# A change to a kernel

A Trainium2 kernel in Tile for eight cores. Each change is traced through the code before it is run; then its result is given, and at the end why.

## The inputs

From the reference program:

~~~python
D_MODEL = 1024
BATCH = 1
SEQ = 256
DEPTH = 2
CHUNK = 64
Q_BLOCK = 128
ROPE_BASE = 10000.0
EPS = 1e-6
MLA_HEADS = 8
MLA_NOPE = 64
MLA_ROPE = 32
MLA_V = 64
MLA_Q_LORA = 256
MLA_KV_LORA = 128
FOX_HEADS = 8
FOX_DIM = 64
RET_HEADS = 4
RET_QK = 256
RET_V = 512
N_GROUPS = 4
EXPERTS_PER_GROUP = 8
N_EXPERTS = N_GROUPS * EXPERTS_PER_GROUP
TOP_K = 2
D_EXPERT = 512
MOE_BLOCK = 128
N_EVEN = (DEPTH + 1) // 2
N_ODD = DEPTH // 2
EVEN_IN = MLA_Q_LORA + MLA_KV_LORA + MLA_ROPE + 3 * FOX_HEADS * FOX_DIM + FOX_HEADS
EVEN_MIX = MLA_HEADS * MLA_V + FOX_HEADS * FOX_DIM
ODD_IN = 2 * RET_HEADS * RET_QK + 2 * RET_HEADS * RET_V
ODD_MIX = RET_HEADS * RET_V
kernel_name = 'hybrid_mla_fox_retention_hmoe'
_drawn_inputs = setup_float32
def setup_float32(seed: int = 0) -> dict:
    key = jax.random.key(0)
    ks = jax.random.split(key, 24)
    nrm = lambda k, shape, fan_in: jax.random.normal(k, shape, jnp.float32) * (fan_in ** -0.5)
    gain = lambda k, shape: 1.0 + 0.02 * jax.random.normal(k, shape, jnp.float32)
    return {
        'x': jax.random.normal(ks[0], (BATCH, SEQ, D_MODEL), jnp.float32),
        'ln_mix_e': gain(ks[1], (N_EVEN, D_MODEL)),
        'w_in_e': nrm(ks[2], (N_EVEN, D_MODEL, EVEN_IN), D_MODEL),
        'ln_q_e': gain(ks[3], (N_EVEN, MLA_Q_LORA)),
        'w_uq_e': nrm(ks[4], (N_EVEN, MLA_Q_LORA, MLA_HEADS * (MLA_NOPE + MLA_ROPE)), MLA_Q_LORA),
        'ln_kv_e': gain(ks[5], (N_EVEN, MLA_KV_LORA)),
        'w_ukv_e': nrm(ks[6], (N_EVEN, MLA_KV_LORA, MLA_HEADS * (MLA_NOPE + MLA_V)), MLA_KV_LORA),
        'b_f_e': 3.0 + 0.5 * jax.random.normal(ks[7], (N_EVEN, FOX_HEADS), jnp.float32),
        'w_out_e': nrm(ks[8], (N_EVEN, EVEN_MIX, D_MODEL), EVEN_MIX),
        'ln_mix_o': gain(ks[9], (N_ODD, D_MODEL)),
        'w_in_o': nrm(ks[10], (N_ODD, D_MODEL, ODD_IN), D_MODEL),
        'w_out_o': nrm(ks[11], (N_ODD, ODD_MIX, D_MODEL), ODD_MIX),
        'ln_ffn': gain(ks[12], (DEPTH, D_MODEL)),
        'w_rg': nrm(ks[13], (DEPTH, D_MODEL, N_GROUPS), D_MODEL),
        'b_rg': 0.01 * jax.random.normal(ks[14], (DEPTH, N_GROUPS), jnp.float32),
        'w_re': nrm(ks[15], (DEPTH, D_MODEL, N_EXPERTS), D_MODEL),
        'b_re': 0.01 * jax.random.normal(ks[16], (DEPTH, N_EXPERTS), jnp.float32),
        'w_gate': nrm(ks[17], (DEPTH, N_EXPERTS, D_MODEL, D_EXPERT), D_MODEL),
        'w_up': nrm(ks[18], (DEPTH, N_EXPERTS, D_MODEL, D_EXPERT), D_MODEL),
        'w_down': nrm(ks[19], (DEPTH, N_EXPERTS, D_EXPERT, D_MODEL), D_EXPERT),
        'ln_f': gain(ks[20], (D_MODEL,)),
    }
def setup_float32(seed=0):
    import zlib
    import numpy as np
    out = dict(_drawn_inputs(seed))
    spreads = {}
    factors = {'ln_q_e': 3.503, 'ln_f': 8.715, 'b_rg': 3.245, 'b_re': 3.544}
    for name, (base, spread) in spreads.items():
        noise = np.random.default_rng([zlib.crc32(name.encode()), seed]).standard_normal(out[name].shape)
        drawn = base * np.exp(spread * noise) if base else spread * noise
        out[name] = __import__('jax').numpy.asarray(drawn.astype(out[name].dtype))
    for name, factor in factors.items():
        out[name] = (out[name] * factor).astype(out[name].dtype)
    return out
def setup_inputs():
    return {k: jnp.asarray(v).astype(jnp.bfloat16) for k, v in setup_float32(0).items()}
~~~

## The kernel

This version passes the check below. Parts that the changes do not touch are left out, as marked.

~~~python
import numpy as np
import concourse.bass as bass
from concourse import mybir
BF = mybir.dt.bfloat16
F32 = mybir.dt.float32
I32 = mybir.dt.int32
ALU = mybir.AluOpType
ACT = mybir.ActivationFunctionType
AX = mybir.AxisListType
GROUPS = [list(range(8))]
EPS = 1e-6
NEG = -1e30
C = 32
LIMIT = C
DEPTH = 3
def input_shard_spec():
    e = (None, ("core_a", "core_b", "hbm"), None, None)
    return {"w_gate": e, "w_up": e, "w_down": e}
def _const_tables():
    p = np.arange(128)
    f = {}
    f["ident"] = np.eye(128)
# ... lines 23 to 30 left out
    co, si = np.tile(np.cos(ang), (2, 1)), np.tile(np.sin(ang), (2, 1))
# ... lines 32 to 45 left out
BF_NAMES = ["ident", "upper", "chunkmask", "causal", "stackI", "pair"]
def kernel(tc, ins, outs):
# ... lines 48 to 61 left out
    ):
        TAGS = {
            "xin": "m0", "wq1": "m0", "xg": "m1", "wk1": "m1", "xgl": "m2", "sqj": "m2", "wv1": "m2", "wc": "m3", "wg1": "m3",
            "hv": "m4", "ag1": "m5", "Ys": "m5", "XT": "m4", "wqkv": "m6", "wo1": "m6",
            "c32": "hallt", "hall": "hallt", "cn": "m4", "X2": "m4", "Ys2": "m5", "sg2": "f0", "P2": "f1", "Pw2": "f2", "hid2": "f3", "PwT2": "h3", "ml": "f0", "xf0": "f0", "xf1": "f1", "xf2": "f2", "xf3": "f3", "tCq": "f0", "qa": "f1", "tSq": "f1", "kc": "f2", "tCk": "f2", "sq2": "f3", "tSk": "f3", "fall": "m4",
            "roq": "g0", "k32": "g0", "q32": "g1", "rok": "g1", "z": "g2", "og": "g2", "za": "g3", "sqo": "g3",
            "cum": "g4", "v1": "g4", "onef": "g5", "ST": "g5", "fin": "g6", "hf32": "g6",
            "wout": "h0", "sgl": "h0", "P0": "h1", "P1": "h2", "PT0": "h3", "PT1": "h4",
        }
        def T(shape, dt, name):
            return sb.tile(shape, dt, name=name, tag=TAGS.get(name, name))
        def bank(dt=F32):
            return pp.tile([128, 512] if dt == F32 else [128, 1024], dt, name="bank", tag="bank")
        xin = T([128, 2, 1024], BF, "xin")
# ... lines 76 to 78 left out
        bfc = T([128, 5, 128], BF, "bfc")
        w_in = ins["w_in_e"][0].rearrange("(p k) n -> p k n", k=8)
        wc = T([128, 8, 416], BF, "wc")
        wqkv = T([128, 8, 3, 64], BF, "wqkv")
        wf8 = T([128, 8, 8], BF, "wf8")
        wuq = T([128, 2, 96], BF, "wuq")
        wukv = T([128, 128], BF, "wukv")
        bfb = T([66, 1], BF, "bfb")
        mlat = T([128, 3, 256], F32, "mlat")
        wout = T([128, 1024], BF, "wout")
        x_own = T([32, 1024], BF, "x_own")
# ... lines 90 to 103 left out
        ident = identt[:]
# ... lines 105 to 108 left out
        def after(d, name):
            tc.add_manual_dep(d.ins, name, mybir.DependencyInfo(mybir.DependencyClass.Sync, mybir.DependencyReason.DATA),
                              reason="order of the bulk loads")
        small = []
        def bulk(out, in_, gate=None):
            d = ld(out=out, in_=in_)
            if len(bulk_log) >= DEPTH:
                after(d, bulk_log[-DEPTH].ins.name)
            if gate is not None:
                after(d, gate.ins.name)
            bulk_log.append(d)
            for o, i in small[:3]:
                ld(out=o, in_=i)
            del small[:3]
        def load_in(t, src, gate=None):
            v = src.rearrange("(p k) n -> p k n", k=8)
            for j in range(2):
                bulk(t[:, 4 * j:4 * j + 4, :], v[:, 4 * j:4 * j + 4, :], gate)
        def load_g(l, e, gate=None):
            wg = wp.tile([128, 8, 512], BF, name="wg", tag="wg")
            load_in(wg, ins["w_gate"][l, e], gate)
            return wg
        def load_u(l, e, gate=None):
            wu = wp.tile([128, 8, 512], BF, name="wu", tag="wu")
            load_in(wu, ins["w_up"][l, e], gate)
            return wu
        def load_gu(l, e, gate=None):
            return load_g(l, e, gate), load_u(l, e, gate)
        def load_dn(l, e, gate=None):
            wd = wp.tile([128, 4, 1024], BF, name="wd", tag="wd")
            v = ins["w_down"][l, e].rearrange("(k p) n -> p k n", p=128)
            for j in range(2):
                bulk(wd[:, 2 * j:2 * j + 2, :], v[:, 2 * j:2 * j + 2, :], gate)
            return wd
# ... lines 143 to 165 left out
        def act(out, in_, func, **kw):
            d = nc.scalar.activation(out, in_, func, **kw)
            tc.add_manual_dep(d.ins, act_state["set"].name, order, reason="table set")
            act_state["last"] = d
            return d
        def act_set(i):
            ins_ = mybir.InstLoadActFuncSet(act_func_set_id=i, name=nc.get_next_instruction_name(),
                                            engine=mybir.EngineType.Activation)
            nc.scalar.add_instruction(ins_)
            if act_state["last"] is not None:
                tc.add_manual_dep(ins_, act_state["last"].ins.name, order, reason="table set")
            act_state["set"] = ins_
# ... lines 178 to 180 left out
        ones = T([128, 128], BF, "ones")
# ... lines 182 to 186 left out
        onef = T([66, 256], F32, "onef")
# ... lines 188 to 196 left out
        lnF = T([128, 43], F32, "lnF")
        wkp = T([128, 8, 64], BF, "wkp")
# ... lines 199 to 201 left out
        wf64 = T([128, 8, 64], BF, "wf64")
# ... lines 203 to 205 left out
        bfp = T([66, 1], F32, "bfp")
        nc.gpsimd.tensor_copy(bfp[0:2, :], bfb[0:2, :])
        wuq2 = T([128, 2, 2, 128], BF, "wuq2")
# ... lines 209 to 217 left out
        nc.gpsimd.tensor_copy(wr[:], wr_bf[:])
        def rsqrt(out, in_, scale=1.0):
            act(out, in_, ACT.Ln, bias=eps_t[0:out.shape[0], :], scale=scale)
            act(out, out, ACT.Exp, scale=-0.5)
        mm = nc.tensor.matmul
        pw = bank()
        for _ in range(24):
            mm(pw[:, 0:128], ones[:], ones[:], start=True, stop=True)
        xgh = T([128, 8, 256], BF, "xg")
        ms = T([128, 2], F32, "ms")
        rsc = T([128, 2], F32, "rsc")
        ec = T([128, 2], F32, "ec")
        sqj = T([128, 1024], BF, "sqj")
        xfs = []
        for tt in range(2):
            pt = bank(BF)
            for k in range(8):
                nc.tensor.transpose(pt[:, k * 128:(k + 1) * 128], xin[:, tt, :].rearrange("p (q k) -> p k q", k=8)[:, k, :], ident)
            for j in range(2):
                xf = T([128, 4, 128], F32, "xf%d" % (2 * tt + j))
                nc.vector.tensor_tensor(xf[:], pt[:, j * 512:(j + 1) * 512].rearrange("p (k t) -> p k t", k=4),
                                        lnT[:, 4 * j:4 * j + 4].unsqueeze(2).to_broadcast([128, 4, 128]), op=ALU.mult)
                nc.scalar.copy(xgh[:, 4 * j:4 * j + 4, tt * 128:(tt + 1) * 128], xf[:])
                xfs.append((tt, j, xf))
        for tt in range(2):
            nc.scalar.activation(sqj[:], xin[:, tt, :], ACT.Square, scale=1.0 / 32, accum_out=ms[:, tt:tt + 1])
        rsqrt(rsc[:], ms[:])
        xgl = T([128, 8, 256], BF, "xgl")
        for tt, j, xf in xfs:
            sl = (slice(None), slice(4 * j, 4 * j + 4), slice(tt * 128, (tt + 1) * 128))
            nc.vector.tensor_tensor(xgl[sl], xf[:], xgh[sl], op=ALU.subtract)
        nc.vector.tensor_scalar(ec[:], ms[:], EPS, EPS, op0=ALU.add, op1=ALU.mult)
        dgf = T([128, 2, 2, 128], F32, "dgf")
        for tt in range(2):
            nc.vector.tensor_scalar(dgf[:, 0, tt, :], identf[:], rsc[:, tt:tt + 1], None, op0=ALU.mult)
            nc.vector.tensor_scalar(dgf[:, 1, tt, :], identf[:], ec[:, tt:tt + 1], None, op0=ALU.mult)
        xhl = (xgh, xgl)
        pkv = bank()
        pqs = [bank(), bank()]
        pX = bank()
        pY = bank()
        def mm_X():
            for k in range(8):
                for j in range(2):
                    mm(pX[64 * j:64 * j + 64, 0:256], wqkv[:, k, j, :], xgh[:, k, :], start=k == 0, stop=k == 7, skip_group_check=True)
        def mm_Y(i):
            for k in range(8):
                for j, w in enumerate((wf64, wkp)):
                    mm(pY[64 * j:64 * j + 64, 0:256], w[:, k, :], xhl[i][:, k, :], start=i == 0 and k == 0, stop=i == 1 and k == 7,
                       skip_group_check=True)
        def mm_kv(i):
            for k in range(8):
                mm(pkv[:, 0:256], wc[:, k, 256:384], xhl[i][:, k, :], start=i == 0 and k == 0, stop=i == 1 and k == 7,
                   skip_group_check=True)
        def mm_q(i, m):
            for k in range(8):
                mm(pqs[m][:, 0:256], wc[:, k, m * 128:(m + 1) * 128], xhl[i][:, k, :], start=i == 0 and k == 0,
                   stop=i == 1 and k == 7, skip_group_check=True)
        prow = bank()
        pm2 = bank()
        mm_q(0, 0)
        mm_q(0, 1)
        mm_kv(0)
        for j in range(2):
            for tt in range(2):
                mm(prow[:, j * 256 + tt * 128:j * 256 + (tt + 1) * 128], onesf[:], dgf[:, j, tt, :], start=True, stop=True)
        rs = T([128, 512], F32, "rs")
        nc.vector.tensor_copy(rs[:], prow[:])
        rsb = rs[:, 0:256]
        epsx = rs[:, 256:512]
        mm_kv(1)
        mm_q(1, 0)
        mm_q(1, 1)
        sq2 = T([128, 3, 256], BF, "sq2")
        ones256 = T([128, 128], BF, "ones256")
        nc.gpsimd.memset(ones256[:], 1.0 / 256)
        ones128 = T([128, 128], BF, "ones128")
        nc.gpsimd.memset(ones128[:], 1.0 / 128)
        nc.gpsimd.tensor_copy(lnF[:, 40:43], lnT[:, 40:43])
        ml = T([128, 2, 256], F32, "ml")
        c32 = T([128, 3, 256], F32, "c32")
        cn = T([128, 2, 3, 256], BF, "cn")
        nc.scalar.activation(sq2[:, 2, :], pkv[:, 0:256], ACT.Square)
        for m in range(2):
            nc.scalar.activation(sq2[:, m, :], pqs[m][:, 0:256], ACT.Square)
        mm_Y(0)
        mm(pm2[:, 256:512], ones128[:], sq2[:, 2, :], start=True, stop=True, skip_group_check=True)
        for m in range(2):
            mm(pm2[:, 0:256], ones256[:], sq2[:, m, :], start=m == 0, stop=m == 1, skip_group_check=True)
        mm_Y(1)
        for mi in (1, 0):
            nc.vector.tensor_tensor(ml[:, mi, :], pm2[:, mi * 256:(mi + 1) * 256], epsx, op=ALU.add)
            act(ml[:, mi, :], ml[:, mi, :], ACT.Ln)
            act(ml[:, mi, :], ml[:, mi, :], ACT.Exp, scale=-0.5)
        for j, src, mi in ((2, pkv[:, 0:256], 1), (0, pqs[0][:, 0:256], 0), (1, pqs[1][:, 0:256], 0)):
            nc.vector.scalar_tensor_tensor(c32[:, j, :], src, lnF[:, 40 + j:41 + j], ml[:, mi, :], op0=ALU.mult, op1=ALU.mult)
            nc.scalar.copy(cn[:, 0, j, :], c32[:, j, :])
            nc.vector.tensor_tensor(cn[:, 1, j, :], c32[:, j, :], cn[:, 0, j, :], op=ALU.subtract)
        mm_X()
        pvf = prow
        for tt in range(2):
            for k in range(8):
                mm(pvf[:, tt * 64:(tt + 1) * 64], xgh[:, k, tt * 128:(tt + 1) * 128], wqkv[:, k, 2, :], start=k == 0, stop=k == 7,
                   skip_group_check=True)
        xres = T([128, 8, 32], F32, "xres")
        pxo = bank()
        for k in range(8):
            mm(pxo[:, k * 32:(k + 1) * 32], x_own[:].rearrange("p (q k) -> p k q", k=8)[:, k, :], ident[0:32, 0:32], start=True, stop=True)
# ... lines 326 to 329 left out
        crow = T([66, 256], BF, "crow")
        zz, zb, cu = z[0:2, :], za[0:2, :], cum[0:2, :]
        nc.vector.tensor_tensor(zz, pY[0:2, 0:256], rs[0:2, 0:256], op=ALU.mult)
        nc.vector.tensor_scalar(zz, zz, bfp[0:2, :], None, op0=ALU.add)
        nc.scalar.activation(zb, zz, ACT.Abs)
        act(zb, zb, ACT.Exp, scale=-1.0)
        act(zb, zb, ACT.Ln, bias=1.0)
        nc.vector.scalar_tensor_tensor(zz, zz, 0.0, zb, op0=ALU.min, op1=ALU.subtract)
        nc.vector.tensor_tensor_scan(cu, onef[0:2, :], zz, 0.0, op0=ALU.mult, op1=ALU.add)
        nc.vector.tensor_copy(cumt[0:2, :], cu)
        nc.vector.scalar_tensor_tensor(crow[0:2, :], cumt[0:2, :], nm[0:2, :], cu, op0=ALU.mult, op1=ALU.add)
        qfT = T([64, 256], BF, "qfT")
        kfT = T([64, 256], BF, "kfT")
        nc.vector.scalar_tensor_tensor(qfT[:], pX[0:64, 0:256], 0.125, rs[0:64, 0:256], op0=ALU.mult, op1=ALU.mult)
        nc.vector.tensor_tensor(kfT[:], pX[64:128, 0:256], rs[64:128, 0:256], op=ALU.mult)
        vf = T([128, 2, 64], BF, "vf")
        for tt in range(2):
            nc.vector.tensor_scalar(vf[:, tt, :], pvf[:, tt * 64:(tt + 1) * 64], rsc[:, tt:tt + 1], None, op0=ALU.mult)
        kT = T([128, 2, 256], BF, "kT")
        qT = T([128, 2, 256], BF, "qT")
        k32 = T([128, 256], F32, "k32")
        q32 = T([128, 256], F32, "q32")
        kc = T([128, 256], F32, "kc")
        nc.gpsimd.tensor_tensor(kc[64:128, :], mlat[64:128, 2, :], rs[64:128, 0:256], op=ALU.mult)
        nc.vector.tensor_tensor(k32[64:128, :], pY[64:128, 0:256], kc[64:128, :], op=ALU.mult)
        pk = bank()
        for i in range(2):
            mm(pk[0:64, 0:256], wukv[:, 0:64], cn[:, i, 2, :], start=i == 0, stop=i == 1)
        pva = pk
        for tt in range(2):
            mm(pva[:, 256 + tt * 64:256 + (tt + 1) * 64], cn[:, 0, 2, tt * 128:(tt + 1) * 128], wukv[:, 64:128], start=True, stop=True)
        pq2 = bank()
        for j in range(2):
            for m in range(2):
                for i in range(2):
                    mm(pq2[:, j * 256:(j + 1) * 256], wuq2[:, j, m, :], cn[:, i, m, :], start=m == 0 and i == 0, stop=m == 1 and i == 1)
        nc.scalar.copy(k32[0:64, :], pk[0:64, 0:256])
        va = T([128, 2, 64], BF, "va")
        nc.scalar.copy(va[:], pva[:, 256:384].rearrange("p (t d) -> p t d", t=2))
        nc.scalar.copy(kT[:, 0, :], k32[:])
        nc.gpsimd.tensor_tensor(kT[:, 1, :], k32[:], kT[:, 0, :], op=ALU.subtract)
        qa = T([128, 2, 256], F32, "qa")
        nc.vector.tensor_tensor(qa[:], pq2[:].rearrange("p (j t) -> p j t", j=2), mlat[:, 0:2, :], op=ALU.mult)
        nc.vector.tensor_tensor(q32[:], qa[:, 0, :], qa[:, 1, :], op=ALU.add)
        nc.scalar.copy(qT[:, 0, :], q32[:])
        nc.vector.tensor_tensor(qT[:, 1, :], q32[:], qT[:, 0, :], op=ALU.subtract)
        nc.vector.tensor_copy(xres[:].rearrange("p k t -> p (k t)"), pxo[:, 0:256])
# ... lines 377 to 382 left out
        for a, (qk, vv, mask) in enumerate(kinds):
# ... lines 384 to 392 left out
            P = T([128, 384], BF, "P%d" % a)
# ... lines 394 to 405 left out
        for a, (qk, vv, mask) in enumerate(kinds):
            P, dgs = soft[a]
            pT = bank()
            PT = T([128, 384], BF, "PT%d" % a)
# ... lines 410 to 426 left out
        def load_wino(name, off, gate):
            wino_l[name] = T([128, 8, 256], BF, name)
            bulk(wino_l[name][:], wino[:, :, off], gate)
            return wino_l[name]
        ysend = T([128, 2, 1026], BF, "ysend")
        yrecv = T([128, 2, 1026], BF, "yrecv")
        def evac_y(banks, add=False):
            for i, (tt, n, pb) in enumerate(banks):
                dst = ysend[:, tt, 0:1024].rearrange("p (k q) -> p k q", k=8)[:, :, 64 * n:64 * n + 64]
                src = pb[:].rearrange("p (q k) -> p k q", k=8)
                if add:
                    nc.vector.tensor_tensor(dst, src, dst, op=ALU.add)
                elif i % 2 == 0:
                    nc.vector.tensor_copy(dst, src)
                else:
                    nc.scalar.copy(dst, src)
        trig = []
        def exchange(w):
            with tc.collective(replica_groups=GROUPS, shared_outs=[yrecv[:]], sems=1) as cc:
                (r,) = cc.sems
                inc = cc.remote_dma_broadcast_einops(
                    yrecv[:, :, 0:w], ysend[:, :, 0:w], remote_sem=r, rearrange="R (S t) a f -> S (R t) a f")
                trig.append(cc.last_trigger)
                cc.wait_inc(r, inc, acquire=[yrecv[:]])
        def reduce_y(fold):
            pr = bank()
            for k in range(8):
                for a in range(2):
                    mm(pr[:, k * 32 + 16 * a:k * 32 + 16 * a + 16], yrecv[:, a, k * 128:(k + 1) * 128], fold[a],
                       start=True, stop=True, skip_group_check=True)
            return pr
        def warm(n, lhsT, rhs):
            pj = bank()
            for _ in range(n):
                mm(pj[0:lhsT.shape[-1], 0:rhs.shape[-1]], lhsT, rhs, start=True, stop=True)
        def allgather(buf, src, **pat):
            with tc.collective(replica_groups=GROUPS, shared_outs=[buf[:]], sems=1) as cc:
                (r,) = cc.sems
                inc = cc.remote_dma_broadcast_einops(buf[:], src, remote_sem=r, **pat)
                trig.append(cc.last_trigger)
                cc.wait_inc(r, inc, acquire=[buf[:]])
        nsq = T([128, 8, 32], BF, "nsq")
# ... lines 469 to 472 left out
        def add_residual(fold=plain_fold):
            pr = reduce_y(fold)
            nc.vector.tensor_tensor(xres[:], pr[:, 0:256].rearrange("p (k t) -> p k t", k=8), xres[:], op=ALU.add)
        def norm_own(g0, out):
            nc.scalar.activation(nsq[:], xres[:], ACT.Square)
            nc.vector.tensor_tensor(xgn[:], xres[:], lnT[:, g0:g0 + 8].unsqueeze(2).to_broadcast([128, 8, 32]), op=ALU.mult)
            pn = bank()
            for k in range(8):
                mm(pn[:, 0:32], ones1k[:], nsq[:, k, :], start=k == 0, stop=k == 7)
            rsqrt(rsn[:], pn[:, 0:32])
            nc.vector.tensor_tensor(out, xgn[:], rsn[:].unsqueeze(1).to_broadcast([128, 8, 32]), op=ALU.mult)
        xgb = T([128, 8, 32], BF, "xgb")
        hsend = T([32, 1056], BF, "hsend")
        hall = T([128, 2, 1056], BF, "hall")
        brb = T([32, 2, 36], F32, "brb")
        pbr = bank()
        mm(pbr[0:32, 0:72], ones[0:1, 0:32], br[:].rearrange("p l n -> p (l n)"), start=True, stop=True)
        nc.vector.tensor_copy(brb[:].rearrange("p l n -> p (l n)"), pbr[0:32, 0:72])
        def moe(l, gu, dn, after_ag):
# ... lines 492 to 503 left out
            for k in range(8):
                nc.tensor.transpose(ph[0:32, k * 128:(k + 1) * 128], xgb[:, k, :], ident)
            L = T([32, 36], F32, "L")
            s8 = T([32, 8], F32, "s8")
# ... lines 508 to 525 left out
            nc.scalar.activation(hsend[:, 512:1024], ph[0:32, 512:1024], ACT.Copy, scale=rq)
            act(ee[:], emf, ACT.Exp, bias=s8[:, 2:3])
            nc.vector.scalar_tensor_tensor(ee[:], emf, m8[:, 1:2], ee[:], op0=ALU.is_ge, op1=ALU.mult, accum_out=s8[:, 3:4])
            nc.vector.reciprocal(s8[:, 5:6], s8[:, 3:4])
# ... lines 530 to 548 left out
            def moe_round(rd):
                P = T([128, 8, C], BF, "Pm")
# ... lines 551 to 557 left out
                XT = T([128, 8, 128], BF, "XT")
# ... lines 559 to 597 left out
                for mh in range(2):
                    for n in range(2):
                        for m in (2 * mh, 2 * mh + 1):
                            for e in range(4):
                                mm(pyb[n][32 * e:32 * e + 32, :], hid[:, e, m, :], dn[e][:, m, n * 512:(n + 1) * 512],
                                   start=m == 0, stop=m == 3, skip_group_check=True)
                for n in range(2):
                    nc.vector.tensor_copy(Ys[:, n * 512:n * 512 + 256], pyb[n][:, 0:256])
                    nc.scalar.copy(Ys[:, n * 512 + 256:n * 512 + 512], pyb[n][:, 256:512])
# ... lines 607 to 665 left out
        yb = []
        for tt in range(2):
# ... lines 668 to 677 left out
        def rest1():
            t1 = trig[-1]
            dn0.append(load_dn(0, 3, t1))
            load_wino("wq1", bass.ds(head * 256, 256), t1)
            load_wino("wk1", bass.ds(head * 256 + 1024, 256), t1)
            load_wino("wv1", bass.ds(pid * 256 + 2048, 256), t1)
            load_wino("wg1", bass.ds(pid * 256 + 4096, 256), t1)
            bulk(wo1[:], ins["w_out_o"][0][bass.ds(pid * 256, 256), :].rearrange("(k p) n -> p k n", p=128), t1)
            bulk(rett[:], ret_blob[:, :, :], t1)
            bulk(decay[:], dec_blob[bass.ds(head, 1), :, :].rearrange("a p n -> p (a n)"), t1)
        wo1 = T([128, 2, 1024], BF, "wo1")
        rett = T([128, 2, 256], F32, "rett")
        cosr, sinr = rett[:, 0, :], rett[:, 1, :]
        decay = T([128, 384], F32, "decay")
        moe(0, gu0, dn0, rest1)
        wq1, wk1, wv1, wg1 = (wino_l[n] for n in ("wq1", "wk1", "wv1", "wg1"))
        wg10 = load_g(1, 0, trig[-1])
        add_residual()
# ... lines 696 to 700 left out
        gu1 = [(wg10, load_u(1, 0, trig[-1]))] + [load_gu(1, e, trig[-1]) for e in range(1, 3)]
        warm(6, h1[:, 7, :], wq1[:, 0:2, :].rearrange("p k n -> p (k n)"))
        hv = T([128, 8, 256], BF, "hv")
        agv = ag1[:].rearrange("p r (k a t) -> p k a r t", k=8, a=2)
# ... lines 705 to 708 left out
        for nm_, w in (("q", wq1), ("k", wk1)):
# ... lines 710 to 720 left out
            nc.gpsimd.tensor_tensor(ro[:, 1, :], tS[:, 0, :], tC[:, 1, :], op=ALU.add)
            rot.append(ro)
        v1 = T([128, 2, 256], BF, "v1")
        for tt in range(2):
            pv_ = bank()
            for k in range(8):
                mm(pv_[:, 0:256], hv[:, k, tt * 128:(tt + 1) * 128], wv1[:, k, :], start=k == 0, stop=k == 7)
            nc.scalar.copy(v1[:, tt, :], pv_[:, 0:256])
# ... lines 729 to 732 left out
        sgl = T([128, 2, 256], F32, "sgl")
        act(sgl[:], psg[:].rearrange("p (m t) -> p m t", m=2), ACT.Silu)
        act_set(6)
        ro_q, ro_k = rot
        pS = bank()
        for m in range(2):
            mm(pS[:, 0:256], ro_k[:, m, 0:128], ro_q[:, m, :], start=m == 0, stop=m == 1)
        for m in range(2):
            mm(pS[:, 256:384], ro_k[:, m, 128:256], ro_q[:, m, 128:256], start=m == 0, stop=m == 1)
        ST = T([128, 384], BF, "ST")
        nc.vector.tensor_tensor(ST[:], pS[:, 0:384], decay[:], op=ALU.mult)
        po1 = bank()
        for mv in range(2):
            dst = po1[:, mv * 256:(mv + 1) * 256]
            mm(dst, v1[:, 0, mv * 128:(mv + 1) * 128], ST[:, 0:256], start=True, stop=False, skip_group_check=True)
            mm(dst[:, 128:256], v1[:, 1, mv * 128:(mv + 1) * 128], ST[:, 256:384], start=False, stop=True, skip_group_check=True)
        po1v = po1[:].rearrange("p (m t) -> p m t", m=2)
        sqo = T([128, 2, 256], BF, "sqo")
        nc.scalar.activation(sqo[:], po1v, ACT.Square)
        og = T([128, 2, 256], BF, "og")
        nc.vector.tensor_tensor(og[:], po1v, sgl[:], op=ALU.mult)
        pno = bank()
        for tt in range(2):
# ... lines 756 to 758 left out
        nc.vector.tensor_copy(ysend[:, :, 1024:1025], pnv)
        nc.vector.tensor_tensor(ysend[:, :, 1025:1026], pnv, ysend[:, :, 1024:1025], op=ALU.subtract)
        yb = []
        for tt in range(2):
            for n in range(2):
                pb = bank()
                for m in range(2):
                    mm(pb[:], og[:, m, tt * 128:(tt + 1) * 128], wo1[:, m, n * 512:(n + 1) * 512], start=m == 0, stop=m == 1)
                yb.append((tt, n, pb))
        evac_y(yb)
        exchange(1026)
        gu1.append(load_gu(1, 3, trig[-1]))
        warm(5, ysend[:, 1, 896:1024], ysend[:, 1, 0:512])
        dn1 = []
        pss = bank()
# ... lines 774 to 781 left out
        def rest3():
            for e in range(4):
                dn1.append(load_dn(1, e, trig[-1]))
        moe(1, gu1, dn1, rest3)
        add_residual()
        fin = T([128, 8, 32], BF, "fin")
        norm_own(32, fin[:])
        fb = T([32, 1024], BF, "fb")
# ... lines 790 to 799 left out
        fall = T([128, 2, 1024], BF, "fall")
# ... lines 801 to 804 left out
~~~

## The check

Each version is built for the chip and then run in the instruction-level simulator with its race detector on. The run must end, and the outputs must be finite and agree with the reference within bounds. A version can fail by a data race, a semaphore race, a deadlock, NaN or inf, wrong values, a read of memory that it has not written, or a refusal by the build. The simulator fills memory that was never written with NaN and refuses most reads of bytes that still belong to an earlier tile. Tile gives a tile its slot at its first write; tiles of one tag take their slots in the order in which the code first writes them, while other ready work may be reordered; a deadlock over slots is found when the kernel is built.

## Change 1, to the kernel above

~~~diff
--- before.py
+++ after.py
@@ -63,7 +63,8 @@
         TAGS = {
             "xin": "m0", "wq1": "m0", "xg": "m1", "wk1": "m1", "xgl": "m2", "sqj": "m2", "wv1": "m2", "wc": "m3", "wg1": "m3",
             "hv": "m4", "ag1": "m5", "Ys": "m5", "XT": "m4", "wqkv": "m6", "wo1": "m6",
-            "c32": "hallt", "hall": "hallt", "cn": "m4", "X2": "m4", "Ys2": "m5", "sg2": "f0", "P2": "f1", "Pw2": "f2", "hid2": "f3", "PwT2": "h3", "ml": "f0", "xf0": "f0", "xf1": "f1", "xf2": "f2", "xf3": "f3", "tCq": "f0", "qa": "f1", "tSq": "f1", "kc": "f2", "tCk": "f2", "sq2": "f3", "tSk": "f3", "fall": "m4",
+            "c32": "hallt", "hall": "hallt", "cn": "m4", "X2": "m4", "Ys2": "m5", "sg2": "f0", "P2": "f1", "Pw2": "f2", "hid2": "f3", "PwT2": "h3", "mlat": "rettm", "rett": "rettm", "rs": "rsd", "decay": "rsd", "x_own": "xofb", "fb": "xofb", "dgf": "hsd", "hsend": "hsd",
+            "sg00": "wf64", "sg01": "wkp", "sg10": "wuq2", "ml": "f0", "xf0": "f0", "xf1": "f1", "xf2": "f2", "xf3": "f3", "tCq": "f0", "qa": "f1", "tSq": "f1", "kc": "f2", "tCk": "f2", "sq2": "f3", "tSk": "f3", "fall": "m4",
             "roq": "g0", "k32": "g0", "q32": "g1", "rok": "g1", "z": "g2", "og": "g2", "za": "g3", "sqo": "g3",
             "cum": "g4", "v1": "g4", "onef": "g5", "ST": "g5", "fin": "g6", "hf32": "g6",
             "wout": "h0", "sgl": "h0", "P0": "h1", "P1": "h2", "PT0": "h3", "PT1": "h4",
@@ -125,7 +126,7 @@
             for j in range(2):
                 bulk(t[:, 4 * j:4 * j + 4, :], v[:, 4 * j:4 * j + 4, :], gate)
         def load_g(l, e, gate=None):
-            wg = wp.tile([128, 8, 512], BF, name="wg", tag="wg")
+            wg = wp.tile([128, 8, 512], BF, name="wg", tag="wg", bufs=5)
             load_in(wg, ins["w_gate"][l, e], gate)
             return wg
         def load_u(l, e, gate=None):
@@ -221,31 +222,34 @@
             act(out, out, ACT.Exp, scale=-0.5)
         mm = nc.tensor.matmul
         pw = bank()
-        for _ in range(24):
+        for _ in range(22):
             mm(pw[:, 0:128], ones[:], ones[:], start=True, stop=True)
         xgh = T([128, 8, 256], BF, "xg")
+        xgl = T([128, 8, 256], BF, "xgl")
         ms = T([128, 2], F32, "ms")
         rsc = T([128, 2], F32, "rsc")
         ec = T([128, 2], F32, "ec")
         sqj = T([128, 1024], BF, "sqj")
         xfs = []
-        for tt in range(2):
-            pt = bank(BF)
-            for k in range(8):
-                nc.tensor.transpose(pt[:, k * 128:(k + 1) * 128], xin[:, tt, :].rearrange("p (q k) -> p k q", k=8)[:, k, :], ident)
-            for j in range(2):
+        for j in range(2):
+            for tt in range(2):
+                pt = bank(BF)
+                for k in range(4):
+                    nc.tensor.transpose(pt[:, k * 128:(k + 1) * 128],
+                                        xin[:, tt, :].rearrange("p (q k) -> p k q", k=8)[:, 4 * j + k, :], ident)
                 xf = T([128, 4, 128], F32, "xf%d" % (2 * tt + j))
-                nc.vector.tensor_tensor(xf[:], pt[:, j * 512:(j + 1) * 512].rearrange("p (k t) -> p k t", k=4),
+                sl = (slice(None), slice(4 * j, 4 * j + 4), slice(tt * 128, (tt + 1) * 128))
+                nc.vector.tensor_tensor(xf[:], pt[:, 0:512].rearrange("p (k t) -> p k t", k=4),
                                         lnT[:, 4 * j:4 * j + 4].unsqueeze(2).to_broadcast([128, 4, 128]), op=ALU.mult)
-                nc.scalar.copy(xgh[:, 4 * j:4 * j + 4, tt * 128:(tt + 1) * 128], xf[:])
-                xfs.append((tt, j, xf))
+                nc.scalar.copy(xgh[sl], xf[:])
+                xfs.append((sl, xf))
+        for _ in range(12):
+            mm(pw[:, 0:128], ones[:], ones[:], start=True, stop=True)
+        for sl, xf in xfs:
+            nc.vector.tensor_tensor(xgl[sl], xf[:], xgh[sl], op=ALU.subtract)
         for tt in range(2):
             nc.scalar.activation(sqj[:], xin[:, tt, :], ACT.Square, scale=1.0 / 32, accum_out=ms[:, tt:tt + 1])
         rsqrt(rsc[:], ms[:])
-        xgl = T([128, 8, 256], BF, "xgl")
-        for tt, j, xf in xfs:
-            sl = (slice(None), slice(4 * j, 4 * j + 4), slice(tt * 128, (tt + 1) * 128))
-            nc.vector.tensor_tensor(xgl[sl], xf[:], xgh[sl], op=ALU.subtract)
         nc.vector.tensor_scalar(ec[:], ms[:], EPS, EPS, op0=ALU.add, op1=ALU.mult)
         dgf = T([128, 2, 2, 128], F32, "dgf")
         for tt in range(2):
@@ -254,40 +258,19 @@
         xhl = (xgh, xgl)
         pkv = bank()
         pqs = [bank(), bank()]
-        pX = bank()
-        pY = bank()
-        def mm_X():
-            for k in range(8):
-                for j in range(2):
-                    mm(pX[64 * j:64 * j + 64, 0:256], wqkv[:, k, j, :], xgh[:, k, :], start=k == 0, stop=k == 7, skip_group_check=True)
-        def mm_Y(i):
-            for k in range(8):
-                for j, w in enumerate((wf64, wkp)):
-                    mm(pY[64 * j:64 * j + 64, 0:256], w[:, k, :], xhl[i][:, k, :], start=i == 0 and k == 0, stop=i == 1 and k == 7,
-                       skip_group_check=True)
-        def mm_kv(i):
-            for k in range(8):
-                mm(pkv[:, 0:256], wc[:, k, 256:384], xhl[i][:, k, :], start=i == 0 and k == 0, stop=i == 1 and k == 7,
-                   skip_group_check=True)
-        def mm_q(i, m):
-            for k in range(8):
-                mm(pqs[m][:, 0:256], wc[:, k, m * 128:(m + 1) * 128], xhl[i][:, k, :], start=i == 0 and k == 0,
-                   stop=i == 1 and k == 7, skip_group_check=True)
+        lat = [(pqs[0], slice(0, 128)), (pqs[1], slice(128, 256)), (pkv, slice(256, 384))]
+        for i in range(2):
+            for h in range(2):
+                for pz, c in lat:
+                    for k in range(4 * h, 4 * h + 4):
+                        mm(pz[:, 0:256], wc[:, k, c], xhl[i][:, k, :], start=i == 0 and k == 0, stop=i == 1 and k == 7)
         prow = bank()
-        pm2 = bank()
-        mm_q(0, 0)
-        mm_q(0, 1)
-        mm_kv(0)
         for j in range(2):
             for tt in range(2):
                 mm(prow[:, j * 256 + tt * 128:j * 256 + (tt + 1) * 128], onesf[:], dgf[:, j, tt, :], start=True, stop=True)
         rs = T([128, 512], F32, "rs")
         nc.vector.tensor_copy(rs[:], prow[:])
-        rsb = rs[:, 0:256]
         epsx = rs[:, 256:512]
-        mm_kv(1)
-        mm_q(1, 0)
-        mm_q(1, 1)
         sq2 = T([128, 3, 256], BF, "sq2")
         ones256 = T([128, 128], BF, "ones256")
         nc.gpsimd.memset(ones256[:], 1.0 / 256)
@@ -297,32 +280,27 @@
         ml = T([128, 2, 256], F32, "ml")
         c32 = T([128, 3, 256], F32, "c32")
         cn = T([128, 2, 3, 256], BF, "cn")
-        nc.scalar.activation(sq2[:, 2, :], pkv[:, 0:256], ACT.Square)
+        kc = T([128, 256], F32, "kc")
+        nc.gpsimd.tensor_tensor(kc[64:128, :], mlat[64:128, 2, :], rs[64:128, 0:256], op=ALU.mult)
         for m in range(2):
             nc.scalar.activation(sq2[:, m, :], pqs[m][:, 0:256], ACT.Square)
+        nc.scalar.activation(sq2[:, 2, :], pkv[:, 0:256], ACT.Square)
+        pY = bank()
+        def mm_Y(i):
+            for k in range(8):
+                for j, w in enumerate((wf64, wkp)):
+                    mm(pY[64 * j:64 * j + 64, 0:256], w[:, k, :], xhl[i][:, k, :], start=i == 0 and k == 0, stop=i == 1 and k == 7,
+                       skip_group_check=True)
         mm_Y(0)
-        mm(pm2[:, 256:512], ones128[:], sq2[:, 2, :], start=True, stop=True, skip_group_check=True)
+        pm2 = bank()
         for m in range(2):
             mm(pm2[:, 0:256], ones256[:], sq2[:, m, :], start=m == 0, stop=m == 1, skip_group_check=True)
+        mm(pm2[:, 256:512], ones128[:], sq2[:, 2, :], start=True, stop=True, skip_group_check=True)
         mm_Y(1)
-        for mi in (1, 0):
-            nc.vector.tensor_tensor(ml[:, mi, :], pm2[:, mi * 256:(mi + 1) * 256], epsx, op=ALU.add)
-            act(ml[:, mi, :], ml[:, mi, :], ACT.Ln)
-            act(ml[:, mi, :], ml[:, mi, :], ACT.Exp, scale=-0.5)
-        for j, src, mi in ((2, pkv[:, 0:256], 1), (0, pqs[0][:, 0:256], 0), (1, pqs[1][:, 0:256], 0)):
-            nc.vector.scalar_tensor_tensor(c32[:, j, :], src, lnF[:, 40 + j:41 + j], ml[:, mi, :], op0=ALU.mult, op1=ALU.mult)
-            nc.scalar.copy(cn[:, 0, j, :], c32[:, j, :])
-            nc.vector.tensor_tensor(cn[:, 1, j, :], c32[:, j, :], cn[:, 0, j, :], op=ALU.subtract)
-        mm_X()
-        pvf = prow
-        for tt in range(2):
-            for k in range(8):
-                mm(pvf[:, tt * 64:(tt + 1) * 64], xgh[:, k, tt * 128:(tt + 1) * 128], wqkv[:, k, 2, :], start=k == 0, stop=k == 7,
-                   skip_group_check=True)
-        xres = T([128, 8, 32], F32, "xres")
-        pxo = bank()
-        for k in range(8):
-            mm(pxo[:, k * 32:(k + 1) * 32], x_own[:].rearrange("p (q k) -> p k q", k=8)[:, k, :], ident[0:32, 0:32], start=True, stop=True)
+        nc.vector.tensor_tensor(ml[:], pm2[:].rearrange("p (m t) -> p m t", m=2),
+                                epsx.unsqueeze(1).to_broadcast([128, 2, 256]), op=ALU.add)
+        act(ml[:], ml[:], ACT.Ln)
+        act(ml[:], ml[:], ACT.Exp, scale=-0.5)
         z = T([66, 256], F32, "z")
         za = T([66, 256], F32, "za")
         cum = T([66, 256], F32, "cum")
@@ -330,50 +308,66 @@
         crow = T([66, 256], BF, "crow")
         zz, zb, cu = z[0:2, :], za[0:2, :], cum[0:2, :]
         nc.vector.tensor_tensor(zz, pY[0:2, 0:256], rs[0:2, 0:256], op=ALU.mult)
-        nc.vector.tensor_scalar(zz, zz, bfp[0:2, :], None, op0=ALU.add)
-        nc.scalar.activation(zb, zz, ACT.Abs)
+        nc.scalar.activation(zb, zz, ACT.Abs, bias=bfp[0:2, :])
         act(zb, zb, ACT.Exp, scale=-1.0)
         act(zb, zb, ACT.Ln, bias=1.0)
-        nc.vector.scalar_tensor_tensor(zz, zz, 0.0, zb, op0=ALU.min, op1=ALU.subtract)
-        nc.vector.tensor_tensor_scan(cu, onef[0:2, :], zz, 0.0, op0=ALU.mult, op1=ALU.add)
+        for n, (j, src, mi) in enumerate(((2, pkv, 1), (0, pqs[0], 0), (1, pqs[1], 0))):
+            nc.vector.scalar_tensor_tensor(c32[:, j, :], src[:, 0:256], lnF[:, 40 + j:41 + j], ml[:, mi, :], op0=ALU.mult, op1=ALU.mult)
+            nc.scalar.copy(cn[:, 0, j, :], c32[:, j, :])
+            if n == 0:
+                nc.vector.tensor_scalar(zz, zz, bfp[0:2, :], 0.0, op0=ALU.add, op1=ALU.min)
+            (nc.gpsimd if n < 2 else nc.vector).tensor_tensor(cn[:, 1, j, :], c32[:, j, :], cn[:, 0, j, :], op=ALU.subtract)
+            if n == 1:
+                nc.vector.tensor_tensor(zz, zz, zb, op=ALU.subtract)
+                nc.vector.tensor_tensor_scan(cu, onef[0:2, :], zz, 0.0, op0=ALU.mult, op1=ALU.add)
         nc.vector.tensor_copy(cumt[0:2, :], cu)
         nc.vector.scalar_tensor_tensor(crow[0:2, :], cumt[0:2, :], nm[0:2, :], cu, op0=ALU.mult, op1=ALU.add)
+        pX = bank()
+        for k in range(8):
+            for j in range(2):
+                mm(pX[64 * j:64 * j + 64, 0:256], wqkv[:, k, j, :], xgh[:, k, :], start=k == 0, stop=k == 7, skip_group_check=True)
+        pvf = prow
+        for tt in range(2):
+            for k in range(8):
+                mm(pvf[:, tt * 64:(tt + 1) * 64], xgh[:, k, tt * 128:(tt + 1) * 128], wqkv[:, k, 2, :], start=k == 0, stop=k == 7,
+                   skip_group_check=True)
+        pk = bank()
+        for i in range(2):
+            mm(pk[0:64, 0:256], wukv[:, 0:64], cn[:, i, 2, :], start=i == 0, stop=i == 1)
+        for tt in range(2):
+            mm(pk[:, 256 + tt * 64:256 + (tt + 1) * 64], cn[:, 0, 2, tt * 128:(tt + 1) * 128], wukv[:, 64:128], start=True, stop=True)
+        xres = T([128, 8, 32], F32, "xres")
+        pxo = bank()
+        for k in range(8):
+            mm(pxo[:, k * 32:(k + 1) * 32], x_own[:].rearrange("p (q k) -> p k q", k=8)[:, k, :], ident[0:32, 0:32], start=True, stop=True)
+        pq2 = bank()
+        for j in range(2):
+            for n, (m, i) in enumerate(((0, 0), (0, 1), (1, 0), (1, 1))):
+                mm(pq2[:, j * 256:(j + 1) * 256], wuq2[:, j, m, :], cn[:, i, m, :], start=n == 0, stop=n == 3)
         qfT = T([64, 256], BF, "qfT")
         kfT = T([64, 256], BF, "kfT")
         nc.vector.scalar_tensor_tensor(qfT[:], pX[0:64, 0:256], 0.125, rs[0:64, 0:256], op0=ALU.mult, op1=ALU.mult)
         nc.vector.tensor_tensor(kfT[:], pX[64:128, 0:256], rs[64:128, 0:256], op=ALU.mult)
         vf = T([128, 2, 64], BF, "vf")
         for tt in range(2):
-            nc.vector.tensor_scalar(vf[:, tt, :], pvf[:, tt * 64:(tt + 1) * 64], rsc[:, tt:tt + 1], None, op0=ALU.mult)
+            nc.scalar.activation(vf[:, tt, :], pvf[:, tt * 64:(tt + 1) * 64], ACT.Copy, scale=rsc[:, tt:tt + 1])
         kT = T([128, 2, 256], BF, "kT")
         qT = T([128, 2, 256], BF, "qT")
         k32 = T([128, 256], F32, "k32")
         q32 = T([128, 256], F32, "q32")
-        kc = T([128, 256], F32, "kc")
-        nc.gpsimd.tensor_tensor(kc[64:128, :], mlat[64:128, 2, :], rs[64:128, 0:256], op=ALU.mult)
         nc.vector.tensor_tensor(k32[64:128, :], pY[64:128, 0:256], kc[64:128, :], op=ALU.mult)
-        pk = bank()
-        for i in range(2):
-            mm(pk[0:64, 0:256], wukv[:, 0:64], cn[:, i, 2, :], start=i == 0, stop=i == 1)
-        pva = pk
-        for tt in range(2):
-            mm(pva[:, 256 + tt * 64:256 + (tt + 1) * 64], cn[:, 0, 2, tt * 128:(tt + 1) * 128], wukv[:, 64:128], start=True, stop=True)
-        pq2 = bank()
-        for j in range(2):
-            for m in range(2):
-                for i in range(2):
-                    mm(pq2[:, j * 256:(j + 1) * 256], wuq2[:, j, m, :], cn[:, i, m, :], start=m == 0 and i == 0, stop=m == 1 and i == 1)
-        nc.scalar.copy(k32[0:64, :], pk[0:64, 0:256])
-        va = T([128, 2, 64], BF, "va")
-        nc.scalar.copy(va[:], pva[:, 256:384].rearrange("p (t d) -> p t d", t=2))
-        nc.scalar.copy(kT[:, 0, :], k32[:])
-        nc.gpsimd.tensor_tensor(kT[:, 1, :], k32[:], kT[:, 0, :], op=ALU.subtract)
+        nc.gpsimd.tensor_copy(kT[64:128, 0, :], k32[64:128, :])
+        nc.gpsimd.tensor_tensor(kT[64:128, 1, :], k32[64:128, :], kT[64:128, 0, :], op=ALU.subtract)
         qa = T([128, 2, 256], F32, "qa")
         nc.vector.tensor_tensor(qa[:], pq2[:].rearrange("p (j t) -> p j t", j=2), mlat[:, 0:2, :], op=ALU.mult)
+        nc.scalar.copy(kT[0:64, 0, :], pk[0:64, 0:256])
         nc.vector.tensor_tensor(q32[:], qa[:, 0, :], qa[:, 1, :], op=ALU.add)
         nc.scalar.copy(qT[:, 0, :], q32[:])
+        nc.vector.tensor_tensor(kT[0:64, 1, :], pk[0:64, 0:256], kT[0:64, 0, :], op=ALU.subtract)
         nc.vector.tensor_tensor(qT[:, 1, :], q32[:], qT[:, 0, :], op=ALU.subtract)
-        nc.vector.tensor_copy(xres[:].rearrange("p k t -> p (k t)"), pxo[:, 0:256])
+        va = T([128, 2, 64], BF, "va")
+        nc.scalar.copy(va[:], pk[:, 256:384].rearrange("p (t d) -> p t d", t=2))
+        nc.scalar.copy(xres[:].rearrange("p k t -> p (k t)"), pxo[:, 0:256])
         po = bank()
         mixT = T([128, 256], BF, "mixT")
         offq = (0, 128)
@@ -442,11 +436,12 @@
                     nc.scalar.copy(dst, src)
         trig = []
         def exchange(w):
-            with tc.collective(replica_groups=GROUPS, shared_outs=[yrecv[:]], sems=1) as cc:
-                (r,) = cc.sems
+            with tc.collective(replica_groups=GROUPS, shared_outs=[yrecv[:]], sems=2) as cc:
+                r, snt = cc.sems
                 inc = cc.remote_dma_broadcast_einops(
-                    yrecv[:, :, 0:w], ysend[:, :, 0:w], remote_sem=r, rearrange="R (S t) a f -> S (R t) a f")
+                    yrecv[:, :, 0:w], ysend[:, :, 0:w], remote_sem=r, local_sem=snt, rearrange="R (S t) a f -> S (R t) a f")
                 trig.append(cc.last_trigger)
+                cc.wait_inc(snt, nc.gpsimd.remote_dma_broadcast_local_sem_inc, acquire_for_writing=[ysend[:]], block_collective=True)
                 cc.wait_inc(r, inc, acquire=[yrecv[:]])
         def reduce_y(fold):
             pr = bank()
@@ -460,10 +455,11 @@
             for _ in range(n):
                 mm(pj[0:lhsT.shape[-1], 0:rhs.shape[-1]], lhsT, rhs, start=True, stop=True)
         def allgather(buf, src, **pat):
-            with tc.collective(replica_groups=GROUPS, shared_outs=[buf[:]], sems=1) as cc:
-                (r,) = cc.sems
-                inc = cc.remote_dma_broadcast_einops(buf[:], src, remote_sem=r, **pat)
+            with tc.collective(replica_groups=GROUPS, shared_outs=[buf[:]], sems=2) as cc:
+                r, snt = cc.sems
+                inc = cc.remote_dma_broadcast_einops(buf[:], src, remote_sem=r, local_sem=snt, **pat)
                 trig.append(cc.last_trigger)
+                cc.wait_inc(snt, nc.gpsimd.remote_dma_broadcast_local_sem_inc, acquire_for_writing=[src], block_collective=True)
                 cc.wait_inc(r, inc, acquire=[buf[:]])
         nsq = T([128, 8, 32], BF, "nsq")
         xgn = T([128, 8, 32], F32, "xgn")
@@ -484,6 +480,7 @@
         xgb = T([128, 8, 32], BF, "xgb")
         hsend = T([32, 1056], BF, "hsend")
         hall = T([128, 2, 1056], BF, "hall")
+        hsend_w = bfc[:].rearrange("p n c -> p (n c)")[:, 0:512]
         brb = T([32, 2, 36], F32, "brb")
         pbr = bank()
         mm(pbr[0:32, 0:72], ones[0:1, 0:32], br[:].rearrange("p l n -> p (l n)"), start=True, stop=True)
@@ -503,6 +500,7 @@
             ph = bank(BF)
             for k in range(8):
                 nc.tensor.transpose(ph[0:32, k * 128:(k + 1) * 128], xgb[:, k, :], ident)
+            warm(5, hsend_w[:, 0:128], hsend_w[:])
             L = T([32, 36], F32, "L")
             s8 = T([32, 8], F32, "s8")
             m8 = T([32, 8], F32, "m8")
@@ -523,7 +521,7 @@
             nc.vector.max(m8[:], emf)
             nc.vector.tensor_scalar(s8[:, 2:3], m8[:, 0:1], -1.0, None, op0=ALU.mult)
             nc.vector.reciprocal(s8[:, 4:5], s8[:, 1:2])
-            nc.scalar.activation(hsend[:, 512:1024], ph[0:32, 512:1024], ACT.Copy, scale=rq)
+            nc.vector.tensor_scalar(hsend[:, 512:1024], ph[0:32, 512:1024], rq, None, op0=ALU.mult)
             act(ee[:], emf, ACT.Exp, bias=s8[:, 2:3])
             nc.vector.scalar_tensor_tensor(ee[:], emf, m8[:, 1:2], ee[:], op0=ALU.is_ge, op1=ALU.mult, accum_out=s8[:, 3:4])
             nc.vector.reciprocal(s8[:, 5:6], s8[:, 3:4])
@@ -601,9 +599,8 @@
                             for e in range(4):
                                 mm(pyb[n][32 * e:32 * e + 32, :], hid[:, e, m, :], dn[e][:, m, n * 512:(n + 1) * 512],
                                    start=m == 0, stop=m == 3, skip_group_check=True)
-                for n in range(2):
-                    nc.vector.tensor_copy(Ys[:, n * 512:n * 512 + 256], pyb[n][:, 0:256])
-                    nc.scalar.copy(Ys[:, n * 512 + 256:n * 512 + 512], pyb[n][:, 256:512])
+                nc.vector.tensor_copy(Ys[:, 0:512], pyb[0][:])
+                nc.scalar.copy(Ys[:, 512:1024], pyb[1][:])
                 for n in range(2):
                     for tt in range(2):
                         pb = bank()
@@ -685,20 +682,25 @@
             bulk(wo1[:], ins["w_out_o"][0][bass.ds(pid * 256, 256), :].rearrange("(k p) n -> p k n", p=128), t1)
             bulk(rett[:], ret_blob[:, :, :], t1)
             bulk(decay[:], dec_blob[bass.ds(head, 1), :, :].rearrange("a p n -> p (a n)"), t1)
+            gate1.append(load_g(1, 0, t1))
+        gate1 = []
         wo1 = T([128, 2, 1024], BF, "wo1")
         rett = T([128, 2, 256], F32, "rett")
         cosr, sinr = rett[:, 0, :], rett[:, 1, :]
         decay = T([128, 384], F32, "decay")
         moe(0, gu0, dn0, rest1)
         wq1, wk1, wv1, wg1 = (wino_l[n] for n in ("wq1", "wk1", "wv1", "wg1"))
-        wg10 = load_g(1, 0, trig[-1])
+        up1 = [load_u(1, 0, trig[-1])]
         add_residual()
         h1 = T([128, 8, 32], BF, "h1")
         norm_own(8, h1[:])
         act_set(18)
         ag1 = T([128, 8, 256], BF, "ag1")
         allgather(ag1, h1[:].rearrange("p k t -> p (k t)"), repeat="R p f -> S p R f")
-        gu1 = [(wg10, load_u(1, 0, trig[-1]))] + [load_gu(1, e, trig[-1]) for e in range(1, 3)]
+        for e in range(1, 3):
+            gate1.append(load_g(1, e, trig[-1]))
+            up1.append(load_u(1, e, trig[-1]))
+        gate1.append(load_g(1, 3, trig[-1]))
         warm(6, h1[:, 7, :], wq1[:, 0:2, :].rearrange("p k n -> p (k n)"))
         hv = T([128, 8, 256], BF, "hv")
         agv = ag1[:].rearrange("p r (k a t) -> p k a r t", k=8, a=2)
@@ -720,12 +722,6 @@
             nc.gpsimd.tensor_tensor(ro[:, 0, :], tC[:, 0, :], tS[:, 1, :], op=ALU.subtract)
             nc.gpsimd.tensor_tensor(ro[:, 1, :], tS[:, 0, :], tC[:, 1, :], op=ALU.add)
             rot.append(ro)
-        v1 = T([128, 2, 256], BF, "v1")
-        for tt in range(2):
-            pv_ = bank()
-            for k in range(8):
-                mm(pv_[:, 0:256], hv[:, k, tt * 128:(tt + 1) * 128], wv1[:, k, :], start=k == 0, stop=k == 7)
-            nc.scalar.copy(v1[:, tt, :], pv_[:, 0:256])
         psg = bank()
         for m in range(2):
             for k in range(8):
@@ -733,24 +729,39 @@
         sgl = T([128, 2, 256], F32, "sgl")
         act(sgl[:], psg[:].rearrange("p (m t) -> p m t", m=2), ACT.Silu)
         act_set(6)
+        v1 = T([128, 2, 256], BF, "v1")
         ro_q, ro_k = rot
         pS = bank()
-        for m in range(2):
-            mm(pS[:, 0:256], ro_k[:, m, 0:128], ro_q[:, m, :], start=m == 0, stop=m == 1)
-        for m in range(2):
-            mm(pS[:, 256:384], ro_k[:, m, 128:256], ro_q[:, m, 128:256], start=m == 0, stop=m == 1)
         ST = T([128, 384], BF, "ST")
-        nc.vector.tensor_tensor(ST[:], pS[:, 0:384], decay[:], op=ALU.mult)
+        for tt in range(2):
+            pv_ = bank()
+            for k in range(8):
+                mm(pv_[:, 0:256], hv[:, k, tt * 128:(tt + 1) * 128], wv1[:, k, :], start=k == 0, stop=k == 7)
+            nc.scalar.copy(v1[:, tt, :], pv_[:, 0:256])
+            if tt == 0:
+                for m in range(2):
+                    mm(pS[:, 0:256], ro_k[:, m, 0:128], ro_q[:, m, :], start=m == 0, stop=m == 1)
+                for m in range(2):
+                    mm(pS[:, 256:384], ro_k[:, m, 128:256], ro_q[:, m, 128:256], start=m == 0, stop=m == 1)
+                nc.vector.tensor_tensor(ST[:], pS[:, 0:384], decay[:], op=ALU.mult)
         po1 = bank()
         for mv in range(2):
             dst = po1[:, mv * 256:(mv + 1) * 256]
             mm(dst, v1[:, 0, mv * 128:(mv + 1) * 128], ST[:, 0:256], start=True, stop=False, skip_group_check=True)
             mm(dst[:, 128:256], v1[:, 1, mv * 128:(mv + 1) * 128], ST[:, 256:384], start=False, stop=True, skip_group_check=True)
         po1v = po1[:].rearrange("p (m t) -> p m t", m=2)
+        og = T([128, 2, 256], BF, "og")
+        nc.vector.tensor_tensor(og[:], po1v, sgl[:], op=ALU.mult)
         sqo = T([128, 2, 256], BF, "sqo")
         nc.scalar.activation(sqo[:], po1v, ACT.Square)
-        og = T([128, 2, 256], BF, "og")
-        nc.vector.tensor_tensor(og[:], po1v, sgl[:], op=ALU.mult)
+        warm(3, hsend_w[:, 0:128], hsend_w[:])
+        yb = []
+        for tt in range(2):
+            for n in range(2):
+                pb = bank()
+                for m in range(2):
+                    mm(pb[:], og[:, m, tt * 128:(tt + 1) * 128], wo1[:, m, n * 512:(n + 1) * 512], start=m == 0, stop=m == 1)
+                yb.append((tt, n, pb))
         pno = bank()
         for tt in range(2):
             for mv in range(2):
@@ -758,18 +769,12 @@
         pnv = pno[:, 0:2].unsqueeze(2)
         nc.vector.tensor_copy(ysend[:, :, 1024:1025], pnv)
         nc.vector.tensor_tensor(ysend[:, :, 1025:1026], pnv, ysend[:, :, 1024:1025], op=ALU.subtract)
-        yb = []
-        for tt in range(2):
-            for n in range(2):
-                pb = bank()
-                for m in range(2):
-                    mm(pb[:], og[:, m, tt * 128:(tt + 1) * 128], wo1[:, m, n * 512:(n + 1) * 512], start=m == 0, stop=m == 1)
-                yb.append((tt, n, pb))
         evac_y(yb)
         exchange(1026)
-        gu1.append(load_gu(1, 3, trig[-1]))
+        up1.append(load_u(1, 3, trig[-1]))
+        gu1 = list(zip(gate1, up1))
         warm(5, ysend[:, 1, 896:1024], ysend[:, 1, 0:512])
-        dn1 = []
+        dn1 = [load_dn(1, e, trig[-1]) for e in range(2)]
         pss = bank()
         for j in range(2):
             mm(pss[:, 0:2], pairm, yrecv[:, :, 1024 + j], start=j == 0, stop=j == 1)
@@ -780,7 +785,7 @@
             nc.vector.tensor_scalar(fold1[:, a, :], stackI, rso[:, a:a + 1], None, op0=ALU.mult)
         add_residual((fold1[:, 0, :], fold1[:, 1, :]))
         def rest3():
-            for e in range(4):
+            for e in range(2, 4):
                 dn1.append(load_dn(1, e, trig[-1]))
         moe(1, gu1, dn1, rest3)
         add_residual()
~~~

### Trace

1. The hunks in diff order, without judgement.
   - TAGS: `mlat`/`rett`, `rs`/`decay`, `x_own`/`fb` and `dgf`/`hsend` are paired. `sg00`, `sg01`, `sg10` join `wf64`, `wkp`, `wuq2`. The pairs `"xgl": "m2", "sqj": "m2"` stay.
   - `load_g`: tag `wg` gets `bufs=5`.
   - Front: 22 warm matmuls plus 12 more; four half-filled `pt` banks; `xgl` is written before `sqj`.
   - Latent projections: one `lat` loop over `pqs[0]`, `pqs[1]`, `pkv`; `pX`, `pY`, `pm2` are taken later; `rsb` is gone.
   - Norm: one `ml` add, Ln and Exp; `kc` moves up.
   - Forget gate: `Abs` gets a bias; the `c32`/`cn` loop has the `zz` steps between.
   - Keys: `kT` is built in partition halves; `vf` and `xres` move to ScalarE.
   - Collectives: a second semaphore `snt`, a local wait.
   - `hsend_w` views `bfc`; new warms; half of `hsend` goes to VectorE.
   - `Ys`: whole banks per engine.
   - Layer 1: `gate1`, `up1`, reordered `v1`, `pS`, `og`, `sqo`, `yb`; two `dn1` loads earlier.

2. Tag pairs. `mlat` is 3·256·4 = 3072 bytes and `rett` 2048. `rs` is 2048 and `decay` 1536. `dgf` is 2·2·128·4 = 2048 and `hsend` 1056·2 = 2112. In each pair the printed uses of the first end before the second is written: `rett` and `decay` are loaded in `rest1`, inside `moe(0, ...)`, after `qa`, `kfT` and `k32`. `hsend` is filled inside `moe`, long after the `prow` matmuls have read `dgf`. These pairs close on that order. The `sg` shapes are in the left-out part of `moe_round`.

3. `wg` with five slots adds 8·512·2 = 8192 bytes per partition. Layer 0 takes four slots and `gate1.append(load_g(1, 0, t1))` the fifth, so that load waits for no layer 0 expert. The next three come after `moe(0, gu0, dn0, rest1)` and use slots it releases. The space total cannot be formed, because the pools' opening lines are left out.

4. Front, the `m2` slot. Three tiles share it: `xgl` (8·256·2 = 4096 bytes), `sqj` (2048) and `wv1` (4096). Before the change the code first wrote `sqj` in `nc.scalar.activation(sqj[:], xin[:, tt, :], ACT.Square, ... accum_out=ms[:, tt:tt + 1])`, and only after `rsqrt(rsc[:], ms[:])` did it write `xgl`. Now it runs `for sl, xf in xfs: nc.vector.tensor_tensor(xgl[sl], xf[:], xgh[sl], op=ALU.subtract)` first, four trips, and the two Squares after. Tiles of one tag get their first write in code order, so `xgl` owns `m2` and `sqj` must wait for its release. The question is whether every reader of `xgl` can finish before `sqj` is written.

5. Readers of `xgl`, through `xhl = (xgh, xgl)`. The `lat` loop at i=1 reads `xhl[1][:, k, :]` for h=0 (k 0..3) and h=1 (k 4..7) in three banks: 24 matmuls. They need `wc` and `xgl`, nothing from `ms`, so these can finish. The last reader is `mm_Y(1)`: 8·2 = 16 matmuls into `pY` with `xhl[1][:, k, :]`. The release of `xgl` depends on all its accessors, these 16 included.

6. What `mm_Y(1)` needs. It accumulates in `pY` after `mm_Y(0)`, whose k=0 matmul is the first write of `pY`. `pY` has tag `bank`. First writes of that tag, in code order, are `pw`, `pt` four times, `pqs[0]`, `pqs[1]`, `pkv`, `prow`, `pY`, `pm2`, and so on. So `pY` gets its bank only after `prow` has its first write.

7. What `prow` needs. Its first write is `mm(prow[...], onesf[:], dgf[:, j, tt, :], start=True, stop=True)` at j=0, tt=0. `dgf[:, 0, tt, :]` is `identf[:]` times `rsc[:, tt:tt + 1]`; `rsc` comes from `rsqrt(rsc[:], ms[:])`; `ms` is the `accum_out` of the two Squares; and each Square writes `sqj`. The j=1 half needs `ec`, also from `ms`.

8. Put together: `sqj` waits for the release of `xgl`. That waits for `mm_Y(1)`, which waits for `mm_Y(0)` and the bank of `pY`. That bank waits for the first write of `prow`, hence `dgf`, `rsc`, `ms`, and `sqj` again. The loop is closed.

9. Could reordering open it? Ready work may move, but `mm_Y(0)` cannot write `pY` ahead of `prow` within tag `bank`, and `sqj` cannot be written ahead of `xgl` within `m2`, although its input `xin` is ready early. Could `m2` have two slots? The pool line is left out. The printed tags place many tiles with disjoint lives on one name, such as `"xin": "m0", "wq1": "m0"`, which fits one slot per tag. In the old order one slot was enough: both Squares ended before `xgl` was written, and no Square needed `xgl`. With one slot the cycle holds on any schedule.

10. PSUM banks otherwise. Before `pxo`, `pqs[0]`, `pqs[1]`, `pkv`, `prow`, `pY`, `pm2`, `pX` and `pk` could be live, eight in all. `pm2` is freed by the `ml` add, and `pkv` by the `c32` step at j=2, so `pxo` and `pq2` find banks if the pool has eight.

11. Accumulation flags. In `lat` the three groups are open together but in three banks, and a `first_mm` clears only its own bank, as the Trainium skill's PSUM page states. In `pm2` the columns 0:256 end at m=1 before 256:512 starts, so clearing the bits there harms no partial sum. `pk` likewise finishes columns 0:256 first.

12. Forget gate arithmetic. `Abs` with `bias=bfp[0:2, :]` gives |z+b|; `zz` then becomes min(z+b, 0), and `zb` is subtracted, as before. `zz` is overwritten after `Abs` reads it, a dependency that Tile tracks.

13. Keys. `kT[0:64, 0, :]` and `kT[0:64, 1, :]` come from `pk[0:64, 0:256]`; rows 64:128 come from `k32[64:128, :]`, written by VectorE from `pY` and `kc`. GpSimd touches only SBUF there, which the Trainium skill's rule against GpSimd in PSUM requires. All 128 rows are written.

14. Collectives and layer 1. `snt` is separate from `r`, and its wait carries `acquire_for_writing` on the source. `hsend_w` reads 512 of 640 loaded columns of `bfc`. `gate1` and `up1` each reach four entries before `zip`, and `dn1` gets e=0,1 then 2,3. No second stop shows in these lines.

15. Weighing. The only failure found is the slot cycle of steps 4 to 9. It is met while slots are assigned at build time, ahead of any value or race. It rests on `m2` having one slot, which the unseen pool line sets and the tag design supports. The forecast is a deadlock found when the kernel is built, from `sqj` being placed behind `xgl` in tag `m2`.

Verdict before the run: it deadlocks (chance of passing: 7 in 100).

### Result

The version deadlocked.

~~~text
concourse.bass_interp.DeadlockException: Deadlock detected!
Tile sqj_247 (needed by I-296, InstActivation from kernel.py::251) is waiting for a slot of tag 'm2' of pool 'sb' (bufs=1); all of that tag's slots are held by xgl_243.
If the tiles on a line above must be live at the same time, raise bufs= for their tag or give some of them another tag.
Core 0, ins I-297, InstActivation from kernel.py::251 deadlocked waiting for instruction I-296, InstActivation from kernel.py::251 to complete in instruction I-297
Core 0, ins I-298, InstActivation from kernel.py::168 deadlocked waiting for instruction I-296, InstActivation from kernel.py::251 to complete in instruction I-298
Core 0, ins I-298, InstActivation from kernel.py::168 deadlocked waiting for instruction I-297, InstActivation from kernel.py::251 to complete in instruction I-298
Core 0, ins I-299, InstActivation from kernel.py::168 deadlocked waiting for instruction I-298, InstActivation from kernel.py::168 to complete in instruction I-299
Core 0, ins I-300, InstTensorScalarPtr from kernel.py::253 deadlocked waiting for instruction I-296, InstActivation from kernel.py::251 to complete in instruction I-300
Core 0, ins I-300, InstTensorScalarPtr from kernel.py::253 deadlocked waiting for instruction I-297, InstActivation from kernel.py::251 to complete in instruction I-300
Core 0, ins I-302, InstTensorScalarPtr from kernel.py::256 deadlocked waiting for instruction I-299, InstActivation from kernel.py::168 to complete in instruction I-302
Core 0, ins I-303, InstTensorScalarPtr from kernel.py::257 deadlocked waiting for instruction I-300, InstTensorScalarPtr from kernel.py::253 to complete in instruction I-303
Core 0, ins I-304, InstTensorScalarPtr from kernel.py::256 deadlocked waiting for instruction I-299, InstActivation from kernel.py::168 to complete in instruction I-304
Core 0, ins I-305, InstTensorScalarPtr from kernels/tile_own_ec9c80
~~~

## Trying a fix

Steps 4 to 9 found this fault. I-296 is the first Square on line 251: `sqj_247` waits for `m2` (bufs=1), held by `xgl_243`, whose last reader `mm_Y(1)` waits through `prow` for that Square. The repair gives `sqj` the tag `m5`, idle until `Ys`.

~~~diff
--- before.py
+++ after.py
@@ -62,5 +62,5 @@
     ):
         TAGS = {
-            "xin": "m0", "wq1": "m0", "xg": "m1", "wk1": "m1", "xgl": "m2", "sqj": "m2", "wv1": "m2", "wc": "m3", "wg1": "m3",
+            "xin": "m0", "wq1": "m0", "xg": "m1", "wk1": "m1", "xgl": "m2", "sqj": "m5", "wv1": "m2", "wc": "m3", "wg1": "m3",
             "hv": "m4", "ag1": "m5", "Ys": "m5", "XT": "m4", "wqkv": "m6", "wo1": "m6",
             "c32": "hallt", "hall": "hallt", "cn": "m4", "X2": "m4", "Ys2": "m5", "sg2": "f0", "P2": "f1", "Pw2": "f2", "hid2": "f3", "PwT2": "h3", "mlat": "rettm", "rett": "rettm", "rs": "rsd", "decay": "rsd", "x_own": "xofb", "fb": "xofb", "dgf": "hsd", "hsend": "hsd",
~~~

With `sqj` in `m5`, both Squares need only `xin` and a free slot, so `rsc`, `dgf`, `prow` and `mm_Y(1)` can follow. `sqj` takes 2048 bytes and `ag1` already sizes `m5` at 4096, so no space is added. `Ys` comes long after the Squares. The remaining risk is a fault that the deadlock hid, in the left-out `sg` tiles, the fifth `wg` slot or the `snt` waits; the printed lines show none. Chance of passing: 82 in 100.

The patched version passed the check.

The run confirms that `sqj` behind `xgl` in `m2` was what stopped the build, and that the rest of the change passes once `sqj` has another tag; the patched version was not run on a chip, and no other hunk was tested alone. The patch cures the fault. It gives up no part of the change: `Ys` must now follow the Squares, as its data already does. A tag of its own would also break the cycle, for 2048 bytes more per partition; that was not tried, and whether the space suffices rests on left-out lines.

## Why change 1 failed

The deciding rule is that the slots of one tag go in order of first write, and that a tag with one slot allows one holder. The first half comes from the text of the check, the second from the message. The tag pair was already in the passing kernel. What protected it there was order: the Squares came first and needed nothing of `xgl`, so `sqj` could always be released.

On a chip. The build stops while the instructions are being ordered, so no program exists and nothing reaches a chip.

The trace in hindsight. Steps 4 to 8 decided it: `sqj` behind `xgl` in `m2`, and `ms` needed before `xgl` can be released. The message settles the doubt of step 9: bufs=1 for pool `sb`.

Step 10 is a guess: "if the pool has eight" rests on a left-out line. So do the layout of the `sg` tiles (step 2) and the space total and the earlier slot count of `wg` (step 3); the patched version, which keeps those tags and slots, passed. No second fault was named, and none showed.

To carry over. When a change moves a tile's first write ahead of another tile of the same one-slot tag, list every access to the first tile and check that none of them waits, through data, slot or PSUM bank order or any other dependency, for an instruction that writes the second.
